# A change to a kernel

A Trainium2 kernel in raw Bass. Each change is traced through the code before it is run; then its result is given, and at the end why.

## The inputs

From the reference program:

~~~python
D_MODEL = 1024
BATCH = 1
SEQ = 512
DEPTH = 2
NORM_EPS = 1e-6
ROPE_BASE = 10000.0
RW_HEADS = 4
RW_HEAD_DIM = 64
RW_DIM = RW_HEADS * RW_HEAD_DIM
RW_DECAY_RANK = 32
RW_A_RANK = 32
RW_V_RANK = 32
RW_GATE_RANK = 64
RW_GN_EPS = 64e-5
RW_IN = 3 * RW_DIM + RW_DECAY_RANK + RW_A_RANK + RW_GATE_RANK
RET_HEADS = 4
RET_HEAD_DIM = 64
RET_DIM = RET_HEADS * RET_HEAD_DIM
RET_CHUNK = 128
RET_IN = 4 * RET_DIM
MLA_HEADS = 8
MLA_NOPE = 64
MLA_ROPE = 32
MLA_V = 64
MLA_Q_RANK = 384
MLA_KV_RANK = 256
MLA_DIM = MLA_HEADS * MLA_V
MLA_IN = MLA_Q_RANK + MLA_KV_RANK + MLA_ROPE
ATTN_BLOCK = 128
IN_DIM = RW_IN + RET_IN + MLA_IN
MIX_DIM = RW_DIM + RET_DIM + MLA_DIM
D_FF = -(-(8 * D_MODEL) // (3 * 256)) * 256
N_EVEN = (DEPTH + 1) // 2
N_ODD = DEPTH // 2
RG_WIDTH = D_MODEL
RG_HEADS = 8
RG_HEAD_DIM = RG_WIDTH // RG_HEADS
RG_CONV = 4
RG_C = 8.0
RG_CONV_LEFT = 2
SC_WIDTH = D_MODEL
SC_CONV = 3
SC_CONV_LEFT = 1
EVEN_IN = 2 * RG_WIDTH + 4 * SC_WIDTH
GLA_HEADS = 4
def setup_inputs(seed=0):
    out = dict(first_inputs(seed))
    for name, value in second_inputs(seed + 1).items():
        if name != "x":
            out[name + "_2"] = value
    return out
def setup_inputs(seed=0):
    import zlib
    import numpy as np
    out = dict(_drawn_inputs(seed))
    spreads = {}
    factors = {'rw_gn_b': 3.125,
     'rw_v0': 28.192,
     'mla_q_norm': 3.71,
     'rg_gate_b_2': 8.0,
     'rw_v1': 6.404,
     'rw_v2': 6.641}
    for name, (base, spread) in spreads.items():
        noise = np.random.default_rng([zlib.crc32(name.encode()), seed]).standard_normal(out[name].shape)
        drawn = base * np.exp(spread * noise) if base else spread * noise
        out[name] = jnp.asarray(drawn.astype(out[name].dtype))
    for name, factor in factors.items():
        out[name] = (out[name] * factor).astype(out[name].dtype)
    return out
~~~

## The kernel

This version passes the check below. Parts that the changes do not touch are left out, as marked.

~~~python
from collections import deque
from contextlib import ExitStack
import numpy as np
import concourse.bass as bass
from concourse import mybir
ALU = mybir.AluOpType
ACT = mybir.ActivationFunctionType
F32 = mybir.dt.float32
F32R = mybir.dt.float32r
I32 = mybir.dt.int32
AX_X = mybir.AxisListType.X
P = 128
D = 1024
T = 512
NT = T // P
# ... lines 16 to 27 left out
MLA_H, MLA_NOPE, MLA_ROPE, MLA_V = 8, 64, 32, 64
# ... lines 29 to 36 left out
GLA_CHUNK = 64
# ... lines 38 to 43 left out
LEVELS = (2, 4, 8, 16, 32)
# ... lines 45 to 79 left out
def constants():
# ... lines 81 to 87 left out
    put("ident", np.eye(P))
# ... lines 89 to 96 left out
    last, first = to == GLA_CHUNK - 1, to == 0
    put("sum_forward", np.where(early, np.where(last, 1.0, -1.0 * (at > to)), at <= to))
# ... lines 99 to 119 left out
def slab_plan():
    plan = []
    tile2 = 2 * DT * P
    for l in range(DEPTH):
# ... lines 124 to 129 left out
        plan.append((f"q_rope{l}", QT * MLA_H * MLA_ROPE))
        plan.append((f"q_nope{l}", QT * MLA_H * MLA_NOPE))
        plan.append((f"kv_up{l}", KVT * MLA_H * (MLA_NOPE + MLA_V)))
# ... lines 133 to 158 left out
def pack_slabs(x):
# ... lines 160 to 165 left out
    for l in range(DEPTH):
# ... lines 167 to 181 left out
        q = x["mla_w_q_up"][l].reshape(Q_RANK, MLA_H, MLA_QK)
        rope = q[:, :, MLA_NOPE:].reshape(Q_RANK, MLA_H * MLA_ROPE)
        nope = q[:, :, :MLA_NOPE].reshape(Q_RANK, MLA_H * MLA_NOPE)
        out[f"q_rope{l}"] = tiles(rope, *range(0, MLA_H * MLA_ROPE, P))
        out[f"q_nope{l}"] = tiles(nope, *range(0, MLA_H * MLA_NOPE, P))
        kv = x["mla_w_kv_up"][l].reshape(KV_RANK, MLA_H, MLA_NOPE + MLA_V)
        v = kv[:, :, MLA_NOPE:].reshape(KV_RANK, MLA_H * MLA_V)
        kn = kv[:, :, :MLA_NOPE].reshape(KV_RANK, MLA_H * MLA_NOPE)
        out[f"kv_up{l}"] = np.concatenate([tiles(kn, *range(0, MLA_H * MLA_NOPE, P)), cols(v, 0, MLA_H * MLA_V)], axis=1)
# ... lines 191 to 262 left out
        self.sem, self.value = None, 0
    def up(self, sem):
        self.given[id(sem)] = self.given.get(id(sem), 0) + 1
        self.sem, self.value = sem, self.given[id(sem)]
        return sem
    def next(self, sem, n=1):
        self.seen[id(sem)] = self.seen.get(id(sem), 0) + n
        return self.seen[id(sem)]
def two_blocks(nc, x_in, pos_in, slabs_in, par_in, small_in, gates_in, con_in, gain_in, out):
    with ExitStack() as ctx:
        def sb(name, shape, dt=F32):
            return ctx.enter_context(nc.sbuf_tensor(name, shape, dt))
        def sem(name):
            return ctx.enter_context(nc.semaphore(name))
# ... lines 277 to 295 left out
        stat = sb("stat", [P, 4, MLA_H * NT])
# ... lines 297 to 305 left out
        accumulators = ctx.enter_context(nc.psum_tensor("accumulators", [P, BANKS, T], F32))
        banks = [accumulators[:, n, :] for n in range(BANKS)]
        def A(t, n=1):
            return arena[:, t:t + n, :]
        FIRST_HALF = slice(0, DT * P)
        SECOND_HALF = slice(DT * P, 2 * DT * P)
# ... lines 312 to 315 left out
        def cst(name):
            o, n = CON[name]
            return con[:, o:o + n]
# ... lines 319 to 332 left out
        psum_ready, act_released, dve_released = sem("psum_ready"), sem("act_released"), sem("dve_released")
        act_done, dve_done, pool_done = sem("act_done"), sem("dve_done"), sem("pool_done")
        released = {"act": act_released, "dve": dve_released}
# ... lines 336 to 360 left out
        latent_ready = sem("latent_ready")
        latents_summed = sem("latents_summed")
        krope_ready = sem("krope_ready")
        krope_turned, qrope_turned, ret_turned = sem("krope_turned"), sem("qrope_turned"), sem("ret_turned")
# ... lines 365 to 371 stand in the diff
        decay_summed = sem("decay_summed")
        decays_ready = sem("decays_ready")
        gram_inputs_ready, ends_ready = sem("gram_inputs_ready"), sem("ends_ready")
        values_ready = sem("values_ready")
# ... lines 376 to 477 left out
            return f"kv_up{l}"
        def qrope_slot(l):
            return f"out{l}_1"
# ... lines 481 to 487 stand in the diff
            return (hd + MLA_H // 2) % MLA_H
        def probabilities(u):
            return A(47 + u % P_TILES)[:, 0, 0:(u % NT + 1) * P]
# ... lines 491 to 494 left out
        def finished(key):
            return book[key][0] + 1
        def bank(key):
            return banks[bank_of[key]]
# ... lines 499 to 501 left out
        def taken(key):
            _, who, count = book[key]
            return released[who], count
        block = ctx.enter_context(nc.Block())
        @block.tensor
        def _(pe):
# ... lines 508 to 515 left out
            def enter(key, owner):
                owned[owner].append(key)
                book[key] = (len(order), owner, len(owned[owner]))
                order.append(key)
                last_user[bank_of[key]] = key
                rotation.append(bank_of[key])
            def group(key, owner):
                b = open_bank(key)
                enter(key, owner)
                return b
# ... lines 526 to 548 left out
            def split_gemm(key, owner, weights, rights, step=None):
                b = group(key, owner)
# ... lines 551 to 561 left out
            def gemm(key, owner, out_rows, weights, rights, step=None, N=T):
                b = group(key, owner)
# ... lines 564 to 571 left out
            rows = slice(0, P)
# ... lines 573 to 582 left out
            def token_major(keys, names, width, between=None):
                held = [open_bank(key) for key in keys]
                for half, name in enumerate(names):
                    high, low = split_slab(name)
                    for j, b in enumerate(held):
                        js = slice(j * P, (j + 1) * P)
                        for k in range(DT // 2):
                            ks = slice(k * width, (k + 1) * width)
                            mm = product(b[:, 0:width], tuple(x[:, js] for x in hn_parts[DT // 2 * half + k]),
                                         (high[:, ks], low[:, ks]), half == 0 and k == 0, half == 1 and k == DT // 2 - 1)
                        if half:
                            enter(keys[j], "act")
# ... lines 595 to 599 left out
            def norm_sum(tag):
                pe.wait_ge(ones_loaded, 16)
                pe.wait_ge(squares_summed, cnt.next(squares_summed))
                gemm(("ss", tag), "act", rows, [cst("ones")], [A(51)[:, 0, :]])
            def norm_columns(tag):
                pe.wait_ge(con_loaded, 16)
                pe.wait_ge(rstd_token_ready, cnt.next(rstd_token_ready))
                b = group(("rt", tag), "dve")
                for j in range(NT):
                    mm = pe.transpose(b[:, j * P:(j + 1) * P], rstd[:, j * P:(j + 1) * P], cst("ident"))
                mm.then_inc(psum_ready, 1)
            def latent_norms(l):
# ... lines 612 to 614 left out
                gemm(("mqs", l), "act", rows, [cst("ones")], [A(0)[:, 0, :]])
                gemm(("mkvs", l), "act", rows, [cst("ones")], [A(QT)[:, 0, :]])
# ... lines 617 to 620 left out
            def decay_and_rate(l):
                pe.wait_ge(lora_ready, cnt.next(lora_ready))
                low_rank(l, 0, slice(0, 32))
                low_rank(l, 1, slice(32, 64))
            def mla(l):
# ... lines 626 to 630 left out
                for m in range(MLA_H // 2):
# ... lines 632 to 636 left out
                for m in range(MLA_H // 2 - 1):
                    key_tile(m)
                for j in range(NT):
                    v = split_slab(f"kv_up{l}")
                    b = group(("vt", l, j), "act")
                    for k in range(KVT):
                        ks = slice(MLA_H // 2 * KVT * P + k * T, MLA_H // 2 * KVT * P + (k + 1) * T)
# ... lines 644 to 646 left out
                pe.wait_ge(krope_spread, 16 * MLA_H * (l + 1))
                units = [(hd, i) for hd in range(MLA_H) for i in range(NT)]
                def attended(pair_of, blocks=range(NT)):
                    key = ("pv", l, pair_of)
                    if blocks[0] == 0:
                        for w in range(8 * pair_of, 8 * pair_of + 8):
                            pe.wait_ge(*taken(("t", l, w)))
                        if pair_of == 0:
                            pe.wait_ge(*taken(("vt", l, NT - 1)))
                        open_bank(key)
                    b = bank(key)
                    for j in blocks:
                        for e in range(2):
                            hd = 2 * pair_of + e
# ... lines 661 to 668 stand in the diff
                    if u < len(units):
                        hd, i = units[u]
                        if i == 0:
                            pe.wait_ge(*taken(("kn", l, hd // 2)))
                            pe.wait_ge(qrope_ready, cnt.next(qrope_ready))
                        gemm(("s", l, u), "act", rows, [q96[0:MLA_QK, q_tile(hd), i * P:(i + 1) * P]],
# ... lines 675 to 681 stand in the diff
                            mm = pe.transpose(b[:, js], probabilities(w)[:, js], cst("ident"))
# ... lines 683 to 688 stand in the diff
                pe.wait_ge(kk_square_ready, cnt.next(kk_square_ready))
                for hp in range(2):
                    gemm(("kks", l, hp), "act", rows, [cst("ones64")], [A(hp)[:, 0, :]])
# ... lines 692 to 698 left out
                attended(MLA_H // 2 - 1)
                retention_scores(l, 1)
            def retention_scores(l, hp):
                for j in range(NT):
                    for e in range(2):
                        r = slice(64 * e, 64 * e + 64)
                        gemm(("rs", l, 2 * hp + e, j), "dve", rows, [A(19 + hp)[r, 0, j * P:(j + 1) * P]],
                             [A(17 + hp)[r, 0, j * P:T]], N=T - j * P)
            def retention(l):
                for hp in range(2):
                    b = group(("ry", l, hp), "act")
# ... lines 710 to 721 left out
                for hp in range(2):
                    pe.wait_ge(*taken(("ry", l, hp)))
                    gemm(("rss", l, hp), "act", rows, [cst("ones64")], [A(41 + hp)[:, 0, :]])
            def rwkv(l, beside):
                pe.wait_ge(bonus_product_ready, cnt.next(bonus_product_ready))
                for hp in range(2):
                    gemm(("bonus", l, hp), "act", rows, [cst("ones64")], [A(37 + hp)[:, 0, :]])
                pe.wait_ge(gram_inputs_ready, cnt.next(gram_inputs_ready))
                Af, Bf, Kf, Rf = 33, 29, 12, 10
                def rows_of(s):
                    return slice(64 * s, 64 * s + 64)
                def block(hp, j):
                    return slice(hp * 256 + j * 64, hp * 256 + j * 64 + 64)
                def gram(name, owner, left, right):
                    heads = [group((name, l, e), owner) for e in range(2)]
                    for hp in range(2):
                        for j in range(NT):
                            for e in range(2):
                                for s in range(2):
                                    c = slice((2 * j + s) * 64, (2 * j + s + 1) * 64)
# ... lines 742 to 745 left out
                def quarters():
                    for p in range(NT):
                        for half in range(2):
                            for s in range(2):
                                yield p, half, s, slice((2 * p + half) * 64, (2 * p + half) * 64 + 64)
# ... lines 751 to 757 left out
                def turned_inverse(n, hp):
                    bk = group(("X", l, n, hp), "act")
                    for p in range(NT):
                        ps = slice(p * P, (p + 1) * P)
                        mm = pe.transpose(bk[:, ps], A(31 + hp)[:, 0, ps], cst("ident"))
# ... lines 763 to 775 left out
                def by_token(name, left, right, hp):
                    bk = group((name, l, hp), "act")
# ... lines 778 to 788 left out
                def token_tiles(n, src):
                    for hp in range(2):
                        b = group(("tok", l, n, hp), "act")
                        for j in range(NT):
                            mm = pe.transpose(b[:, j * P:(j + 1) * P], A(src + hp)[:, 0, j * P:(j + 1) * P],
                                              cst("ident"))
# ... lines 795 to 799 left out
                last = len(LEVELS) - 1
                for n in range(len(LEVELS)):
# ... lines 802 to 817 left out
                    if n == last - 1:
                        low_rank(l, 2, slice(64, 128))
# ... lines 820 to 822 left out
                for hp in range(2):
                    pe.wait_ge(*taken(("Xt", l, last, hp)))
# ... lines 825 to 829 left out
                def chunk_products(name, owner, terms):
                    ways = [group((name, l, n), owner) for n in range(2)]
                    for c0 in range(0, NC - 1, 2):
                        j = c0 // 2
                        for hp in range(2):
                            o = j * P + hp * 64
                            for n, (left, right) in enumerate(terms):
                                for e in range(2):
                                    hd = 2 * hp + e
                                    for c in range(c0, min(c0 + 2, NC - 1)):
                                        r = slice(64 * (c % 2), 64 * (c % 2) + 64)
# ... lines 841 to 844 left out
                def read_keys():
                    ways = [group(("read", l, s), "dve") for s in range(2)]
# ... lines 847 to 857 left out
                def own_outputs():
                    outputs_of.extend(group(("y", l, s), "act") for s in range(2))
# ... lines 860 to 879 left out
                for c in range(1, NC - 1):
                    if c in (3, 5):
                        beside(2)
                    bk = group(("st", l, c), "dve")
# ... lines 884 to 887 left out
                    for hp in range(2):
                        o = hp * 64
                        for e in range(2):
                            er = slice(64 * e, 64 * e + 64)
# ... lines 892 to 909 left out
                for hp in range(2):
                    for s in range(2):
                        pe.wait_ge(*taken(("y", l, s)))
                    gemm(("ymean", l, hp), "dve", rows, [cst("ones64")], [A(49 + hp)[:, 0, :]])
                beside(1)
                for hp in range(2):
                    pe.wait_ge(y_squares_ready, cnt.next(y_squares_ready))
                    gemm(("yvar", l, hp), "act", rows, [cst("ones64")], [A(51 + hp)[:, 0, :]])
            for l in range(DEPTH):
# ... lines 919 to 932 left out
                def rotary_key():
                    pe.wait_ge(*taken(("rv", l, NT - 1)))
                    b = group(("kr", l), "dve")
                    for j in range(NT):
                        js = slice(j * P, (j + 1) * P)
                        mm = pe.transpose(b[:, js], A(KEY_TOKEN)[:, 0, js], cst("ident"))
# ... lines 939 to 963 left out
                def out_finish(m, ks):
# ... lines 965 to 967 left out
                    enter(("o", l, m), "dve")
# ... lines 969 to 984 left out
                            split_gemm(("up", l, 0), "dve", split_tiles(both, DT * P, DT), fn_parts, parts_step)
# ... lines 986 to 1021 left out
            def half_norm_sum(half):
# ... lines 1023 to 1025 left out
                pe.matmul(b[:, ts], cst("ones"), A(51)[:, 0, ts], start=True, stop=True).then_inc(psum_ready, 1)
# ... lines 1027 to 1078 left out
            def gate_rows():
                pe.wait_ge(*taken(("gv", 0, NT - 1)))
                b = group("lr", "dve")
                for j in range(NT):
                    js = slice(j * P, (j + 1) * P)
                    mm = pe.transpose(b[:, js], A(GATE_TOKEN)[:, 0, js], cst("ident"))
                mm.then_inc(psum_ready, 1)
            def gla_gates(hd):
# ... lines 1087 to 1089 left out
                for j in range(NT):
                    js = slice(j * P, (j + 1) * P)
                    for d, b in enumerate(ways):
                        r = slice(GATE_ROWS * d, GATE_ROWS * d + 1 + GATE_RANK)
                        mm = pe.matmul(b[:, js], A(24)[r, 0, js], small[r, o:o + P], start=(j == 0), stop=(j == NT - 1))
                mm.then_inc(psum_ready, 2)
            def gla_sums(hd):
                for d in range(2):
                    pe.wait_ge(*taken(("gz", hd, d)))
                ways = [group(("gc", hd, half), "act") for half in range(2)]
                for d in range(2):
                    for j in range(NT):
                        for half, b in enumerate(ways):
                            r = slice(GLA_CHUNK * half, GLA_CHUNK * (half + 1))
                            o = (d * NT + j) * GLA_CHUNK
                            mm = pe.matmul(b[:, o:o + GLA_CHUNK], gla_t(hd, d, 0)[r, j * P:(j + 1) * P],
                                           cst(("sum_forward", "sum_backward")[d])[r], start=(d == 0 and j == 0),
# ... lines 1107 to 1120 left out
            def gla_squares(hd, b=None):
                b = b or group(("gss", hd), "act")
                for eh in range(2):
                    pe.wait_ge(*taken(("go", hd, eh)))
                for eh in range(2):
                    mm = pe.matmul(b[:, :], cst("ones"), gla_square_tile(hd, eh), start=(eh == 0), stop=(eh == 1))
                mm.then_inc(psum_ready, 1)
            def gla_scores(hd):
                long, short = (group(("gs", hd, n), "dve") for n in range(2))
                early, late = slice(0, GLA_CHUNK), slice(GLA_CHUNK, P)
                for j in range(NT):
                    js = slice(j * P, (j + 1) * P)
                    ss = slice(j * GLA_CHUNK, (j + 1) * GLA_CHUNK)
                    queries = [gla_t(hd, d, 1)[:, js] for d in range(2)]
                    keys = [gla_t(hd, d, 2)[:, js] for d in range(2)]
                    pe.matmul(long[early, js], keys[0][:, early], queries[0], start=(j == 0), stop=(j == NT - 1))
                    mm = pe.matmul(long[late, js], keys[1][:, late], queries[1], start=(j == 0), stop=(j == NT - 1))
# ... lines 1138 to 1140 left out
            def gla_keys(hd):
                pe.wait_ge(gla_inputs_ready, cnt.next(gla_inputs_ready))
                for d in range(2):
                    b = group(("gkt", hd, d), "act")
                    for j in range(NT):
                        js = slice(j * P, (j + 1) * P)
                        mm = pe.transpose(b[:, js], gla_t(hd, d, 0)[:, js], cst("ident"))
                    mm.then_inc(psum_ready, 1)
            def gla_products(hd):
                for d in range(2):
                    pe.wait_ge(*taken(("gkt", hd, d)))
                for step in range(NT - 1):
                    b = group(("gkv", hd, step), "dve")
# ... lines 1154 to 1158 left out
            def gla_outputs(hd):
                pe.wait_ge(gla_pt_ready, cnt.next(gla_pt_ready))
                for eh in range(2):
                    b = group(("go", hd, eh), "act")
                    for j in range(NT):
                        js = slice(j * P, (j + 1) * P)
                        pe.matmul(b[:, js], gv(j)[:, hd * 256 + eh * P:hd * 256 + (eh + 1) * P], A(GLA_PT + hd % 2)[:, 0, js],
# ... lines 1166 to 1169 left out
                    for n in range(1, NT):
                        for d in range(2):
                            j = n if d == 0 else NT - 1 - n
                            js = slice(j * P, (j + 1) * P)
                            mm = pe.matmul(b[:, js], gla_state(hd, d, n)[:, eh * P:(eh + 1) * P], gla_read(hd, d)[:, js],
                                           start=False, stop=(n == NT - 1 and d == 1))
                    mm.then_inc(psum_ready, 1)
            def tokens(j):
                for n in range(2):
                    b = group(("ht", j, n), "act")
                    for i in range(4):
                        mm = pe.transpose(b[:, i * P:(i + 1) * P], h[:, 4 * n + i, j * P:(j + 1) * P], cst("ident"))
# ... lines 1182 to 1209 left out
            last_squares = group(("gss", 3), "act")
# ... lines 1211 to 1213 left out
            for n in range(2):
                w = []
                held = [group(("oo", j, n), "dve") for j in range(NT)]
# ... lines 1217 to 1240 left out
        def _(act):
            cnt = Count()
            f = act.activation
            def copy_out(key, dst, rows=slice(0, P), n=T, scale=1.0, func=ACT.Copy):
                act.wait_ge(psum_ready, finished(key))
                b = bank(key)
                f(dst, b[rows, 0:n], func, scale=scale).then_inc(cnt.up(act_released), 1)
# ... lines 1248 to 1285 left out
            for l in range(DEPTH):
# ... lines 1287 to 1358 left out
                for g in range(2):
                    copy_out(("qr", l, g), A(43 + g)[:, 0, :], scale=-MLA_SCALE)
                prepare(f"q_nope{l}")
                for m in range(MLA_H // 2):
# ... lines 1363 to 1365 left out
                act.wait_ge(krope_spread, 16 * MLA_H * (l + 1))
# ... lines 1367 to 1372 left out
                for m in range(MLA_H // 2 - 1):
                    both_heads(("kn", l, m), 31 + 2 * m)
                for j in range(NT):
                    copy_out(("vt", l, j), A(39 + j)[:, 0, :])
                act.wait_ge(praw_used, cnt.next(praw_used, 3))
                for u in range(MLA_H * NT + 4):
                    w = u - 4
                    if u == 3:
                        both_heads(("kn", l, MLA_H // 2 - 1), 29 + MLA_H)
                    if w == MLA_H * NT - 1:
                        for hp in range(2):
                            ins = f(A(hp)[:, 0, :], A(12 + hp)[:, 0, :], ACT.Square, scale=pr(f"k_k{l}", hp))
                            ins.then_inc(cnt.up(kk_square_ready if hp else act_done), 1)
                    if 0 <= w < MLA_H * NT and T_OWNER[w % NT] == "act":
                        act.wait_ge(psum_ready, finished(("t", l, w)))
                        i = w % NT
# ... lines 1389 to 1397 stand in the diff
                        if u >= P_TILES:
# ... lines 1399 to 1404 stand in the diff
                    inverse_length(("kks", l, hp), A(31 + hp)[:, 0, :])
                act.wait_ge(decay_summed, cnt.next(decay_summed))
                f(A(33, 2), A(25, 2), ACT.Exp, scale=-HALF_E).then_inc(cnt.up(decays_ready), 1)
                f(A(35, 2), A(27, 2), ACT.Exp, scale=HALF_E).then_inc(cnt.up(decays_ready), 1)
# ... lines 1409 to 1411 left out
                f(A(27, 2), A(27, 2), ACT.Exp, scale=-HALF_E).then_inc(cnt.up(decays_ready), 1)
                if l:
                    for hp in range(2):
                        act.wait_ge(psum_ready, finished(("vgate", l, hp)))
# ... lines 1416 to 1422 stand in the diff
                    f(A(39 + hp)[:, 0, :], b[:, :], ACT.Copy).then_inc(cnt.up(act_done), 1)
                    f(A(41 + hp)[:, 0, :], b[:, :], ACT.Square).then_inc(cnt.up(act_released), 1)
                act.wait_ge(values_ready, cnt.next(values_ready))
                for hp in range(2):
                    inverse_root(("rss", l, hp), A(hp)[:, 0, :], 64)
                for hp in range(2):
                    copy_out(("bonus", l, hp), A(37 + hp)[:, 0, :])
                for e in range(2):
                    copy_out(("L", l, e), A(17 + e)[:, 0, :])
# ... lines 1432 to 1440 left out
                for n in range(len(LEVELS)):
                    for hp in range(2):
                        copy_out(("X", l, n, hp), A(21 + hp)[:, 0, :])
                    if n < 2:
                        copy_out(("MV", l, n), A(35 + n)[:, 0, :])
                        token_tiles((1, 3)[n])
# ... lines 1447 to 1452 stand in the diff
                        act.wait_ge(mix_ret_ready, cnt.next(mix_ret_ready))
                        for i in range(2):
                            copy_out(("z", l, 2, i), A(39 + i)[:, 0, :])
# ... lines 1456 to 1464 left out
                for n in range(2):
                    copy_out(("Nc", l, n), A(27 + n)[:, 0, 0:(4 - n) * P], n=(4 - n) * P)
# ... lines 1467 to 1578 left out
            for m in range(DT - 1):
                prepare(f"even_out{m}")
                copy_out(("eo", m), A(16 + m)[:, 0, :])
# ... lines 1582 to 1630 left out
            def gla_exps(hd):
# ... lines 1632 to 1642 left out
                for d in range(2):
                    middle = GLA_CHUNK - 1 if d == 0 else GLA_CHUNK
                    f(gla_pair(hd, d)[:, :, middle::P], cst("ones")[:, 0:2 * NT].rearrange("p (a j) -> p a j", a=2),
# ... lines 1646 to 1680 left out
            def gla_kt(hd):
                for d in range(2):
                    copy_out(("gkt", hd, d), A(GLA_KT + d)[:, 0, :])
# ... lines 1684 to 1697 left out
            def tokens(j):
                for n in range(2):
                    copy_out(("ht", j, n), token_h(j, n))
# ... lines 1701 to 1743 left out
        def _(dve):
# ... lines 1745 to 1760 left out
            def scaled(key, dst, rows=slice(0, P)):
                dve.wait_ge(psum_ready, finished(key))
                tt(dst, bank(key)[rows, :], rstd[rows, :], MUL).then_inc(cnt.up(dve_released), 1)
# ... lines 1764 to 1767 left out
            def norm_columns(tag):
                dve.wait_ge(psum_ready, finished(("rt", tag)))
                b = bank(("rt", tag))
                cp(rstd_token[:, :], b[:, :].rearrange("p (j t) -> p j t", t=P)[:, :, 0]).then_inc(cnt.up(dve_released), 1)
                dve.wait_ge(cnt.sem, cnt.value)
                cp(stat[:, 0, 0:1], stat[:, 1, 0:1]).then_inc(cnt.up(rstd_column_ready), 1)
# ... lines 1774 to 1799 left out
            dve.memset(stat[:, :, :], 0.0).then_inc(cnt.up(dve_done), 1)
# ... lines 1801 to 1810 left out
            def residual(key, slab_of, gain, highs, lows, gained=False):
                acc = A(51)[:, 0, :]
                for m in range(DT + 1):
                    if m < DT:
# ... lines 1815 to 1817 left out
                        tt(h[:, m, :], h[:, m, :], b[:, :], ADD).then_inc(cnt.up(dve_released), 1)
# ... lines 1819 to 1834 left out
            def recurrence_rates():
# ... lines 1836 to 1845 left out
                dve.reciprocal(splus[:, :], splus[:, :]).then_inc(cnt.up(dve_done), 1)
# ... lines 1847 to 1849 left out
                sq = stat[:, 0, 0:2 * DT]
# ... lines 1851 to 1866 left out
            for l in range(DEPTH):
# ... lines 1868 to 1915 left out
                cp(stat[:, 0, 0:1], stat[:, 1, 0:1]).then_inc(cnt.up(rstd_token_ready), 1)
# ... lines 1917 to 1932 left out
                cp(stat[:, 0, 0:1], stat[:, 1, 0:1]).then_inc(cnt.up(shifted_ready), 1)
# ... lines 1934 to 1947 left out
                cp(A(30)[64:96, 0, :], bank(("kr", l))[64:96, :]).then_inc(cnt.up(dve_released), 1)
                dve.wait_ge(cnt.sem, cnt.value)
                cp(stat[:, 0, 0:1], stat[:, 1, 0:1]).then_inc(cnt.up(krope_scaled), 1)
# ... lines 1951 to 1985 left out
                for g in range(2):
# ... lines 1987 to 1990 left out
                    for i in range(4):
                        r = slice(32 * i, 32 * i + 32)
                        tt(A(q_tile(4 * g + i))[64:96, 0, :], q[r], tmp[r], ADD).then_inc(cnt.up(qrope_ready), 1)
                dve.wait_ge(cnt.sem, cnt.value)
                def decay_scan(hp):
                    dve.wait_ge(*taken(("z", l, 0, hp)))
                    dve.tensor_tensor_scan(A(27 + hp)[:, 0, :], cst("carry"), A(25 + hp)[:, 0, :], 0.0, MUL, ADD).then_inc(cnt.up(dve_done), 1)
# ... lines 1998 to 2003 stand in the diff
                        n = (u % NT + 1) * P
                        dve.wait_ge(psum_ready, finished(("s", l, u)))
                        b = bank(("s", l, u))
                        dve.tensor_tensor_reduce(b[:, 0:n], b[:, 0:n], cst("causal")[:, T - n:T], 1.0, -NEG, ADD, MIN,
                                                 accum_out=stat[:, 1, u:u + 1]).then_inc(cnt.up(bias_ready), 1)
                    w = u - 4
                    if 0 <= w < MLA_H * NT and T_OWNER[w % NT] == "dve":
                        i = w % NT
# ... lines 2012 to 2023 stand in the diff
                    lambda hp: A(14 + hp)[:, 0, :])
                def removal_key():
                    for hp in range(2):
# ... lines 2027 to 2038 left out
                def decayed():
# ... lines 2040 to 2047 left out
                    for hp in range(2):
                        end = decay_end[:, hp, :, None].broadcast_to((P, NC, RW_CHUNK))
# ... lines 2050 to 2052 left out
                for hp in range(2):
                    off = 0
                    for j in range(NT):
                        n = T - j * P
                        for hd in (2 * hp, 2 * hp + 1):
                            dve.wait_ge(psum_ready, finished(("rs", l, hd, j)))
                            b = bank(("rs", l, hd, j))
                            dst = flat(43 + 5 * hp, 5)[:, (hd % 2) * 1280 + off:(hd % 2) * 1280 + off + n]
# ... lines 2061 to 2066 stand in the diff
                def bonus_values():
                    dve.wait_ge(values_ready, cnt.next(values_ready))
                    for hp in range(2):
                        dve.wait_ge(*taken(("bonus", l, hp)))
# ... lines 2071 to 2087 left out
                def own(name):
                    return cst(name)[:, None, :].broadcast_to((P, NC, RW_CHUNK))
# ... lines 2090 to 2093 left out
                def every(name):
                    return cst(name)[:, None, None, :].broadcast_to((P, 2, NT, RW_CHUNK))
                for e in range(2):
                    dve.wait_ge(psum_ready, finished(("N", l, 1)))
                    b = bank(("N", l, e))
                    tt(A(31, 2)[:, :, e * 256:(e + 1) * 256].rearrange("p h (j t) -> p h j t", t=RW_CHUNK), four(b[:, :]),
                       every("own_upper_pair"), MUL).then_inc(cnt.up(dve_released), 1)
# ... lines 2101 to 2104 left out
                for e in range(2):
                    dve.wait_ge(psum_ready, finished(("M", l, 1)))
                    b = bank(("M", l, e))
                    tt(eight(A(51 + e)[:, 0, :]), eight(b[:, :]), own("own_upper_strict"), MUL).then_inc(cnt.up(dve_released), 1)
                for n, width in enumerate(LEVELS):
                    for hp in range(2):
                        dve.wait_ge(psum_ready, finished(("T1", l, n, hp)))
                        tt(four(A(49 + hp)[:, 0, :]), both_banks(("T1", l, n, hp)), every(f"upper_off{width}"),
                           MUL).then_inc(cnt.up(dve_released), 1)
                    if n in spread_beside:
                        spread_beside[n]()
                    for hp in range(2):
# ... lines 2117 to 2122 left out
                        tt(x, x, both_banks(("Xt", l, n, hp)), ADD).then_inc(cnt.up(dve_released), 1)
# ... lines 2124 to 2128 left out
                for n in range(2):
                    dve.wait_ge(psum_ready, finished(("G", l, 1)))
                    width = (NC - 1 + 1 - n) // 2 * P
                    tt(A(49 + n)[:, 0, 0:width], bank(("G", l, n))[:, 0:width], A(51 + n)[:, 0, 0:width],
                       ADD).then_inc(cnt.up(dve_released), 1)
                for k in MIX_ORDER[2:4]:
                    out_low(k)
                def own_scores(name, to):
                    for e in range(2):
                        dve.wait_ge(psum_ready, finished((name, l, 1)))
                        b = bank((name, l, e))
                        tt(eight(A(to + e)[:, 0, :]), eight(b[:, :]), own("own_upper"), MUL).then_inc(cnt.up(dve_released), 1)
                def read_keys():
                    r = A(10, 2).rearrange("p h (j s t) -> p (h j) s t", s=2, t=RW_CHUNK)
                    for s in range(2):
                        dve.wait_ge(psum_ready, finished(("read", l, 1)))
                        tt(r[:, :, s, :], r[:, :, s, :], eight(bank(("read", l, s))[:, :]), ADD).then_inc(cnt.up(dve_released), 1)
# ... lines 2146 to 2150 left out
                for c in range(1, NC - 1):
                    dve.wait_ge(psum_ready, finished(("st", l, c)))
                    new = state[:, (c + 1) * P:(c + 2) * P]
                    tt(new, bank(("st", l, c))[:, 0:P], A(27 + c % 2)[:, 0, c // 2 * P:(c // 2 + 1) * P],
                       ADD).then_inc(cnt.up(dve_released), 1)
# ... lines 2156 to 2159 left out
                for hp in range(2):
# ... lines 2161 to 2163 left out
                    stt(y, b[:, :], -1.0 / RW_HD, y, MUL, ADD).then_inc(cnt.up(dve_released), 1)
# ... lines 2165 to 2180 left out
                for half in range(2):
                    for j in range(half * FH, (half + 1) * FH):
# ... lines 2183 to 2193 left out
                        tt(a, A(j % 2)[:, 0, :], b[:, :], MUL).then_inc(cnt.up(dve_released), 1)
# ... lines 2195 to 2199 left out
                    if half == 0:
                        for m in range(DT):
# ... lines 2202 to 2204 left out
                            tt(h[:, m, :], h[:, m, :], b[:, :], ADD).then_inc(cnt.up(dve_released), 1)
# ... lines 2206 to 2234 left out
            def gated(m):
                for d in range(2):
# ... lines 2237 to 2240 left out
                    step = slice(None) if d == 0 else slice(None, None, -1)
# ... lines 2242 to 2248 left out
            def convolved(m):
# ... lines 2250 to 2252 left out
                dve.wait_ge(dve_released, taken(("xa", m))[1])
# ... lines 2254 to 2257 left out
            def short_conv_input(m):
                dve.wait_ge(psum_ready, finished(("xb", m)))
                tt(A(23)[:, 0, :], bank(("xb", m))[:, :], rstd_squared, MUL).then_inc(cnt.up(dve_released), 1)
            def short_conv(m):
# ... lines 2262 to 2265 left out
                tt(xg[:, 1:1 + T], b[:, :], A(23)[:, 0, :], MUL).then_inc(cnt.up(dve_released), 1)
# ... lines 2267 to 2275 left out
            for m in range(DT):
# ... lines 2277 to 2293 left out
                tt(yb, b[:, :], c, MUL).then_inc(cnt.up(dve_released), 1)
                last = m == DT - 1
                if last:
# ... lines 2297 to 2301 left out
                if last:
# ... lines 2303 to 2354 left out
            cp(stat[:, 0, 0:1], stat[:, 1, 0:1]).then_inc(cnt.up(rstd_token_ready), 1)
            for m in range(8):
                dve.wait_ge(psum_ready, finished(("qk", m)))
                stt(A(m)[:, 0, :], bank(("qk", m))[:, :], P ** -0.5 if m < 4 else 1.0, rstd[:, :], MUL,
                    MUL).then_inc(cnt.up(dve_released), 1)
# ... lines 2360 to 2362 left out
            def gla_log_gates(hd):
                for d in range(2):
                    dve.wait_ge(gla_log_ready, cnt.next(gla_log_ready))
                    stt(gla_t(hd, d, 0), bank(("gz", hd, d))[:, :], 0.0, gla_t(hd, d, 1), MIN, SUB).then_inc(cnt.up(dve_released), 1)
# ... lines 2367 to 2385 left out
            def gla_masked(hd):
# ... lines 2387 to 2394 left out
                tt(f4(pt), f4(bank(("gs", hd, 0))[:, :]), cst("gla_long")[:, None, :].broadcast_to((P, NT, P)),
                   MUL).then_inc(cnt.up(dve_released), 1)
                tt(within, bank(("gs", hd, 1))[:, 0:256].rearrange("p (j t) -> p j t", t=GLA_CHUNK),
                   cst("gla_short")[:, None, :].broadcast_to((P, NT, GLA_CHUNK)), MUL).then_inc(cnt.up(dve_released), 1)
# ... lines 2399 to 2403 left out
            def gla_states(hd):
                dve.wait_ge(psum_ready, finished(("gkv", hd, 0)))
                both = (flat(35, 3) if hd % 2 else ring_low_plain[:, OUT_SLOT, :])[:, 0:512]
                cp(both, bank(("gkv", hd, 0))[:, :]).then_inc(cnt.up(dve_released), 1)
                for step in range(1, NT - 1):
# ... lines 2409 to 2411 left out
                    for d in range(2):
                        j = step if d == 0 else NT - 1 - step
                        stt(gla_state(hd, d, step + 1), gla_state(hd, d, step), gla_through[:, hd % 3, d, j:j + 1],
                            b[:, d * 256:(d + 1) * 256], MUL, ADD).then_inc(cnt.up(dve_released if d else dve_done), 1)
            def gla_gated(hd):
# ... lines 2417 to 2424 left out
                if hd < 2:
                    dve.wait_ge(cnt.sem, cnt.value)
                    cp(stat[:, 0, 0:1], stat[:, 1, 0:1]).then_inc(cnt.up(gla_o_used), 1)
# ... lines 2428 to 2434 left out
            cp(A(24)[0:2 * GATE_ROWS, 0, :], bank("lr")[0:2 * GATE_ROWS, :]).then_inc(cnt.up(dve_released), 1)
# ... lines 2436 to 2476 left out
            for n in range(2):
                for j in range(NT):
                    dve.wait_ge(out_square_ready, cnt.next(out_square_ready))
                    tt(out_tile(j, n), bank(("oo", j, n))[:, :], A(OUT_GAIN + n)[:, 0, :], MUL).then_inc(cnt.up(dve_released), 1)
# ... lines 2481 to 2614 left out
~~~

## The check

Each version is built for the chip and then run in the instruction-level simulator with its race detector on. The run must end, and the outputs must be finite and agree with the reference within bounds. A version can fail by a data race, a semaphore race, a deadlock, NaN or inf, wrong values, a read of memory that it has not written, or a refusal by the build. The simulator fills memory that was never written with NaN and refuses most reads of bytes that still belong to an earlier tile.

## Change 1, to the kernel above

~~~diff
--- before.py
+++ after.py
@@ -365,7 +365,7 @@
         krope_spread = sem("krope_spread")
         qrope_ready = sem("qrope_ready")
         bias_ready = sem("bias_ready")
-        rows_scaled = sem("rows_scaled")
+        sums_inverted = sem("sums_inverted")
         ret_rope_ready = sem("ret_rope_ready")
         mix_ret_ready = sem("mix_ret_ready")
         kk_square_ready = sem("kk_square_ready")
@@ -481,7 +481,7 @@
         def spread_slot(l):
             return f"out{l}_0"
         TOKENS = (slice(0, T // 2), slice(T // 2, T))
-        T_OWNER = ("dve", "act", "act", "act")
+        T_OWNER = ("dve", "act", "dve", "act")
         P_TILES = 6
         VALUE_UNITS = {0: (0,), 2: (1,), 4: (2, 3)}
         def q_tile(hd):
@@ -661,8 +661,15 @@
                             mm = pe.matmul(b[64 * e:64 * e + 64, j * P:T], A(39 + j)[:, 0, hd * 64:(hd + 1) * 64],
                                            turned(l, hd)[:, j, j * P:T], start=(j == 0), stop=(j == NT - 1))
                     if blocks[-1] == NT - 1:
-                        enter(key, "act")
+                        enter(key, "dve")
                         mm.then_inc(psum_ready, 1)
+                def spread_factors(pair_of):
+                    pe.wait_ge(sums_inverted, cnt.next(sums_inverted))
+                    b = group(("factor", l, pair_of), "act")
+                    for j in range(NT):
+                        js = slice(j * P, (j + 1) * P)
+                        mm = pe.transpose(b[:, js], A(4 + pair_of)[:, 0, js], cst("ident"))
+                    mm.then_inc(psum_ready, 1)
                 for u in range(len(units) + 3):
                     if u == 3:
                         key_tile(MLA_H // 2 - 1)
@@ -675,7 +682,7 @@
                              [k96[0:MLA_QK, hd, 0:(i + 1) * P]], N=(i + 1) * P)
                     if 0 <= u - 3 < len(units):
                         w = u - 3
-                        pe.wait_ge(rows_scaled, cnt.next(rows_scaled))
+                        pe.wait_ge(*taken(("s", l, w)))
                         b = group(("t", l, w), T_OWNER[w % NT])
                         for j in range(units[w][1] + 1):
                             js = slice(j * P, (j + 1) * P)
@@ -683,6 +690,9 @@
                         mm.then_inc(psum_ready, 1)
                     if u >= 13 and (u - 13) % 8 in VALUE_UNITS:
                         attended((u - 13) // 8, VALUE_UNITS[(u - 13) % 8])
+                    if u >= 12 and u % 8 == 4 and u < len(units):
+                        spread_factors((u - 12) // 8)
+                spread_factors(MLA_H // 2 - 1)
                 if l:
                     gemm(("vlow", l), "act", slice(0, 32), [small[:, V1 + 32 * k:V1 + 32 * (k + 1)] for k in range(2)],
                          [A(14 + k)[:, 0, :] for k in range(2)])
@@ -1389,9 +1399,8 @@
                         f(turned(l, w // NT)[:, 0:i + 1, i * P:(i + 1) * P],
                           bank(("t", l, w))[:, 0:(i + 1) * P].rearrange("p (j t) -> p j t", t=P),
                           ACT.Copy).then_inc(cnt.up(act_released), 1)
-                    last = 14 + max(VALUE_UNITS)
-                    if u >= last and (u - last) % 8 == 0 and (u - last) // 8 < MLA_H // 2 - 1:
-                        copy_out(("pv", l, (u - last) // 8), A(4 + (u - last) // 8)[:, 0, :])
+                    if u >= 13 and u % 8 == 5 and u < MLA_H * NT:
+                        copy_out(("factor", l, (u - 13) // 8), A(4 + (u - 13) // 8)[:, 0, :])
                     if u < MLA_H * NT:
                         act.wait_ge(psum_ready, finished(("s", l, u)))
                         act.wait_ge(bias_ready, cnt.next(bias_ready))
@@ -1399,6 +1408,7 @@
                             act.wait_ge(psum_ready, finished(("t", l, u - P_TILES)))
                         f(probabilities(u), bank(("s", l, u))[:, 0:(u % NT + 1) * P], ACT.Exp, bias=stat[:, 1, u:u + 1],
                           scale=-1.0, accum_out=stat[:, 2, u:u + 1]).then_inc(cnt.up(act_released), 1)
+                copy_out(("factor", l, MLA_H // 2 - 1), A(3 + MLA_H // 2)[:, 0, :])
                 if l:
                     copy_out(("vlow", l), A(2)[0:32, 0, :], rows=slice(0, 32))
                 for hp in range(2):
@@ -1416,7 +1426,6 @@
                         b = bank(("vgate", l, hp))
                         f(A(hp)[:, 0, :], b[:, :], ACT.Sigmoid, bias=pr(f"v0{l}", hp)).then_inc(cnt.up(act_released), 1)
                     act.preload_act_table_set(ROOTS)
-                copy_out(("pv", l, MLA_H // 2 - 1), A(3 + MLA_H // 2)[:, 0, :])
                 for hp in range(2):
                     act.wait_ge(psum_ready, finished(("ry", l, hp)))
                     b = bank(("ry", l, hp))
@@ -1447,6 +1456,7 @@
                     if n == 2:
                         prepare(f"out{l}_0", 1)
                     if n == 3:
+                        act.wait_ge(*taken(("pv", l, MLA_H // 2 - 1)))
                         for k in MIX_ORDER[0:2]:
                             high(MIX_HIGH[k], A(k)[:, 0, :])
                     if n == len(LEVELS) - 2:
@@ -1998,6 +2008,11 @@
                 def decay_before():
                     dve.wait_ge(cnt.sem, cnt.value)
                     tt(A(25, 2), A(27, 2), A(25, 2), SUB).then_inc(cnt.up(decay_summed), 1)
+                def scaled_values(pair_of):
+                    dve.wait_ge(psum_ready, finished(("pv", l, pair_of)))
+                    dve.wait_ge(*taken(("factor", l, pair_of)))
+                    y = A(4 + pair_of)[:, 0, :]
+                    tt(y, bank(("pv", l, pair_of))[:, :], y, MUL).then_inc(cnt.up(dve_released), 1)
                 between = {2 * NT: lambda: decay_scan(0), 4 * NT: lambda: decay_scan(1), 6 * NT: decay_before}
                 for u in range(MLA_H * NT + 4):
                     if u < MLA_H * NT:
@@ -2012,12 +2027,13 @@
                         dve.wait_ge(psum_ready, finished(("t", l, w)))
                         cp(turned(l, w // NT)[:, 0:i + 1, i * P:(i + 1) * P],
                            bank(("t", l, w))[:, 0:(i + 1) * P].rearrange("p (j t) -> p j t", t=P)).then_inc(cnt.up(dve_released), 1)
-                    w = u - 1
-                    if 0 <= w < MLA_H * NT:
-                        dve.wait_ge(*taken(("s", l, w)))
-                        dve.reciprocal(stat[:, 3, w:w + 1], stat[:, 2, w:w + 1]).then_inc(cnt.up(dve_done), 1)
-                        dve.wait_ge(cnt.sem, cnt.value)
-                        ts(probabilities(w), probabilities(w), stat[:, 3, w:w + 1], None, MUL).then_inc(cnt.up(rows_scaled), 1)
+                    if u >= 18 and u % 8 == 2 and (u - 18) // 8 < MLA_H // 2 - 1:
+                        scaled_values((u - 18) // 8)
+                    if u >= 9 and u % 8 == 1:
+                        dve.wait_ge(*taken(("s", l, u - 2)))
+                        factors = A(4 + (u - 9) // 8)[:, 0, :].rearrange("p (j e c) -> p e j c", j=NT, e=2)
+                        sums = stat[:, 2, u - 9:u - 1].rearrange("p (e j) -> p e j", j=NT)[:, :, :, None]
+                        dve.reciprocal(factors, sums.broadcast_to((P, 2, NT, 64))).then_inc(cnt.up(sums_inverted), 1)
                     if u in between:
                         between[u]()
                 r_, k_, v_ = (lambda hp: A(10 + hp)[:, 0, :]), (lambda hp: A(12 + hp)[:, 0, :]), (
@@ -2061,6 +2077,7 @@
                             tt(dst, b[:, 0:n], con[:, o + hd * T:o + hd * T + n], MUL).then_inc(cnt.up(dve_released), 1)
                         off += n
                     if hp == 0:
+                        scaled_values(MLA_H // 2 - 1)
                         removal_key()
                 keys()
                 decayed()
~~~

### Trace

1. Hunks in order.
- Semaphore `rows_scaled` becomes `sums_inverted`.
- `T_OWNER` gives the i=2 transposes to "dve".
- PE: `attended` enters `pv` as "dve"; new `spread_factors` transposes A(4+pair) into a `factor` bank owned by "act".
- PE: `t` waits on the release of `s` instead of `rows_scaled`; `spread_factors` runs at u=12, 20, 28 and after the loop.
- ACT: `pv` copies leave; `factor` copies into A(4..7) come at u=13, 21, 29 and after the loop.
- ACT: a wait on pv 3 is added at n == 3.
- DVE: `scaled_values` at u=18, 26, 34 and after the hp=0 retention scores; the per-unit reciprocal and row scaling leave; a broadcast reciprocal into A(4..7) comes at u=9, 17, 25, 33.

2. Is the arithmetic still softmax? PV is now the sum of unscaled exponentials, multiplied afterwards by one over the row sum. At u=9 the sums are `stat[:, 2, 0:8]`, viewed as (e j): unit 4e+j, heads 0 and 1. `factors` is "p (j e c) -> p e j c", so column j*128 + e*64 + c holds the inverse for token p of block j and head e. 4·2·64 = 512 fills the tile. Transposing block j puts it at row 64e+c, column j*128+p. `attended` writes head 2·pair+e at rows 64e..64e+63 with tokens along the columns. The layouts agree. At u=33 the slice is 24:32, the last pair.

3. Are the sums complete? At u=9 DVE waits on `taken(("s", l, 7))`; the exp of unit 7 carries both `accum_out` and that release. ACT releases come in order, so units 0 to 6 are covered. At u=33 the wait is for unit 31. This closes.

4. Release counts: the owner must release in PE's entry order.
- ACT: PE trip 12 enters s12, t9, factor 0, then s13. ACT trip 12 releases s12 (t8 is dve); trip 13 does t9, factor 0, then s13. They are equal. Trips 20 and 28 repeat it. At the end PE has t31 (u=34), factor 3, `vlow`; ACT does t31 at u=35, the squares on other semaphores, factor 3, `vlow`. They are equal.
- DVE: PE trip 17 enters t14, then pv 0; t16 follows at trip 19. DVE trip 18 releases t14, then pv 0; t16 follows at trip 20. At the end t30 and pv 2 come on PE trip 33 and DVE trip 34.
- pv 3: PE enters it after the omitted lines 692 to 698 and before `retention_scores(l, 1)`. DVE releases it after the hp=0 scores. The call for hp=0 is not printed, but DVE consumes hp=0 before hp=1, so the new position fits if the call lies in the omitted span.

5. Can the engines wait in a ring? PE trip 12 needs DVE trip 9, which needs s9 and ACT exp 7, both earlier. ACT trip 13 needs factor 0 from PE trip 12. PE trip 13 needs t0..t7, released by ACT and DVE trips up to 11. DVE trip 18 needs s18, pv 0 from PE trip 17 and factor 0 from ACT trip 13; its bias 18 is already issued, so ACT can go on. DVE trip 34 needs PE trip 33. PE's tail factor 3 needs DVE trip 33, which comes before DVE's wait for pv 2. No cycle appears there.

6. Does pv 3 close a ring? DVE waits for it before `removal_key`. PE reaches `attended(3)` after kks and the omitted lines, which presumably hold the gates and hp=0 scores. ACT copies factor 3 at once after its loop, then `vlow` and kks, and `decay_summed` comes from DVE u=24. What ACT's omitted lines 1409 to 1411 wait for cannot be read. No printed wait closes a cycle.

7. Bank pressure: pv 0 holds a bank from trip 13 to DVE trip 18, and each trip takes two groups plus one factor in eight. After pv 0 is entered at trip 17, s18, t15, s19, t16, s20, t17 and factor 1 go before its bank could come round if there are eight banks in rotation. By then DVE trip 18 needs only PE work up to s18. The allocator body is left out, but no release comes later than a PE trip depends on.

8. A(4+pair): reciprocal write, PE read after `sums_inverted`, ACT overwrite after `psum_ready` of the transposes, DVE in-place product after `taken(("factor", ...))`. Each handover has a wait. Is A(4) still live at u=9, where it was formerly overwritten at u=18? If the latents lie there, PE's last printed `kv_up` use is `key_tile(3)` at u=3. The Trainium skill's TensorE page says matmuls complete in program order, and DVE waits for exp 7, behind s7.

9. Probabilities: six slots at A(47..52). Exp u waits for `finished(("t", l, u - 6))`, and PE reads only after `taken(("s", l, w))`, so dropping the in-place scaling loses no ordering. Retention scores write A(43..52) after `rs` psum counts that follow every transpose on PE.

10. `turned` now has i=2 from DVE. Its reuse was guarded by `psum_ready` of `t`, which follows the earlier `attended` on PE; DVE waits for the same count. `attended` waits for all eight `t` releases with their own owners.

11. `decay_before` at u=24 waits for DVE's latest count, now the t20 copy on `dve_released`, issued after `decay_scan(1)` at u=16. It still stands behind the scan.

12. Later readers: ACT formerly wrote A(4..7) itself. Now `high(MIX_HIGH[k], A(k)...)` follows the wait on pv 3, whose count covers pairs 0 to 2. ACT's write of A(39+hp), which held values, waits for `ry`, behind pv 3 on PE.

13. Operands: the reciprocal has three free dims in SBUF with a stride-zero input; the product has one PSUM and one SBUF input; `factor` transposes are 128×128 fp32 into one bank. The Trainium skill's PSUM page allows a VectorE instruction one PSUM tensor input, which holds here.

14. Weighing: counts, layout and handovers agree on the printed lines. The riskiest new access is the earlier DVE write of A(4..7), closed for PE's reads by `dve.wait_ge(*taken(("s", l, u - 2)))`. An unseen reader of those tiles, or an unseen ACT wait ahead of `vgate`, is the remaining doubt. The forecast is a pass.

Verdict before the run: it passes the check (chance of passing: 76 in 100).

### Result

The version passed the check. It also gave the right result on a Trainium2 chip.

## Why change 1 passed

A near version failed with a data race:

~~~text
PsumBankConflict: PSUM bank conflict (core 0): PE WRITE(accumulators) and the earlier DVE READ(accumulators) both use PSUM bank 0, partitions 0-31, and nothing orders them: the earlier instruction is DVE instruction #188 and engine PE is only synchronized with DVE instructions through #187.
Prior Instruction I-14309 : DVE TensorCopy wait:S[psum_ready]>=79 out=[dt.float32@ring_low_plain_50_set+2304:[[4096, 128], [512, 3], [1, 128]]] in=[dt.float32@accumulators_set:[[4096, 128], [1, 384]]]  update:S[dve_released]++1
[cut]
~~~

From that version to this one:

~~~diff
--- before.py
+++ after.py
@@ -2023,6 +2023,4 @@
                                                  accum_out=stat[:, 1, u:u + 1]).then_inc(cnt.up(bias_ready), 1)
                     w = u - 4
-                    if u >= 18 and u % 8 == 2 and (u - 18) // 8 < MLA_H // 2 - 1:
-                        scaled_values((u - 18) // 8)
                     if 0 <= w < MLA_H * NT and T_OWNER[w % NT] == "dve":
                         i = w % NT
@@ -2030,4 +2028,6 @@
                         cp(turned(l, w // NT)[:, 0:i + 1, i * P:(i + 1) * P],
                            bank(("t", l, w))[:, 0:(i + 1) * P].rearrange("p (j t) -> p j t", t=P)).then_inc(cnt.up(dve_released), 1)
+                    if u >= 18 and u % 8 == 2 and (u - 18) // 8 < MLA_H // 2 - 1:
+                        scaled_values((u - 18) // 8)
                     if u >= 9 and u % 8 == 1:
                         dve.wait_ge(*taken(("s", l, u - 2)))
~~~

The easiest thing to break was the order of DVE's releases. `taken` returns only a semaphore and a count, and `enter` fixes that count by the owner's entry order on PE. The change makes both transposes with i=2 and the `pv` groups "dve". On PE trip 17, t14 is entered first (w = 17 - 3), then `pv` 0. DVE therefore has to release t14 before `pv` 0, and both fall on its trip 18. The printed order keeps this: the `cp(turned(l, w // NT)...` block stands before `if u >= 18 and u % 8 == 2`. Trips 26 (t22, `pv` 1) and 34 (t30, `pv` 2) repeat it.

The near version differs only in calling `scaled_values` before that copy. The product's increment then met the count meant for the t group, so PE could reuse that bank while the copy still read it. The message fits: DVE #188 is a TensorCopy reading 384 columns, (2 + 1)·128, thus a t with i=2, and PE is ordered only through #187, likely the `scaled_values` product. The message does not say which trip. The rule comes from the code's counting; the skill's PSUM page adds that a PE write meeting a DVE read in one bank and quadrant is a collision. The near version on a chip: not run.

The trace in hindsight. Step 4 decided it: "DVE trip 18 releases t14, then pv 0" against PE's same entry order, repeated for t30 and `pv` 2. The recount agrees. No step's conclusion is false; step 4 only lists ACT's squares after t31, while the code issues them before that copy, on other semaphores, so no release count moves. Step 14 did rank the A(4..7) write as riskiest, whereas the near version broke at the release order that step 4 had already closed. Step 4's hp=0 retention scores, step 6's "presumably hold" and its lines 1409 to 1411, and step 7's allocator body rested on left-out lines. The simulator pass settles for that run that they bring no deadlock or detected race, and that no left-out reader of A(4..7) breaks it; the chip run gave the right result too.

To carry over. When a change gives one engine several kinds of PSUM group whose releases share a counting semaphore, list PE's `enter` order beside that engine's release order, trip by trip, especially where two releases fall on the same trip.
